# A change to a kernel

A Trainium2 kernel in raw Bass. Each change is traced through the code before it is run; then its result is given, and at the end why.

## The inputs

From the reference program:

~~~python
D_MODEL = 1024
BATCH = 1
SEQ = 512
DEPTH = 1
D_FF = 2816
FOX_HEADS = 8
FOX_HEAD_DIM = 64
FOX_WIDTH = FOX_HEADS * FOX_HEAD_DIM
Q_BLOCK = 128
GLA_HEADS = 4
GLA_DK = 64
GLA_DV = 128
GLA_KEY_WIDTH = GLA_HEADS * GLA_DK
GLA_VAL_WIDTH = GLA_HEADS * GLA_DV
GLA_GATE_RANK = 16
GLA_TAU = 16.0
GLA_CHUNK = 64
NORM_EPS = 1e-6
IN_SPLITS = [FOX_WIDTH, FOX_WIDTH, FOX_WIDTH, FOX_HEADS,
             GLA_KEY_WIDTH, GLA_KEY_WIDTH, GLA_VAL_WIDTH, GLA_GATE_RANK, GLA_VAL_WIDTH,
             D_MODEL, D_MODEL]
D_IN = sum(IN_SPLITS)
IN_OFFSETS = [sum(IN_SPLITS[:i + 1]) for i in range(len(IN_SPLITS) - 1)]
kernel_name = "hybrid_fox_gla_gated_macaron"
_drawn_inputs = setup_inputs
def setup_inputs(seed: int = 0) -> dict:
    key = jax.random.key(seed)
    ks = jax.random.split(key, 24)
    L = DEPTH
    def w(k, shape, fan_in):
        return jax.random.normal(k, shape, jnp.float32) * fan_in ** -0.5
    def gain(k, n):
        return 1.0 + 0.05 * jax.random.normal(k, (L, n), jnp.float32)
    return {
        "x": jax.random.normal(ks[0], (BATCH, SEQ, D_MODEL), jnp.float32),
        "ffn1_pre_g": gain(ks[1], D_MODEL),
        "ffn1_w_gate": w(ks[2], (L, D_MODEL, D_FF), D_MODEL),
        "ffn1_w_up": w(ks[3], (L, D_MODEL, D_FF), D_MODEL),
        "ffn1_w_down": w(ks[4], (L, D_FF, D_MODEL), D_FF),
        "ffn1_post_g": gain(ks[5], D_MODEL),
        "mix_pre_g": gain(ks[6], D_MODEL),
        "w_in": w(ks[7], (L, D_MODEL, D_IN), D_MODEL),
        "b_forget": 0.1 * jax.random.normal(ks[8], (L, FOX_HEADS), jnp.float32),
        "w_alpha_up": w(ks[9], (L, GLA_GATE_RANK, GLA_KEY_WIDTH), GLA_GATE_RANK),
        "b_alpha": 0.1 * jax.random.normal(ks[10], (L, GLA_KEY_WIDTH), jnp.float32),
        "gla_norm_g": gain(ks[11], GLA_VAL_WIDTH),
        "w_branch_fox": w(ks[12], (L, FOX_WIDTH, D_MODEL), FOX_WIDTH),
        "w_branch_gla": w(ks[13], (L, GLA_VAL_WIDTH, D_MODEL), GLA_VAL_WIDTH),
        "w_out": w(ks[14], (L, D_MODEL, D_MODEL), D_MODEL),
        "mix_post_g": gain(ks[15], D_MODEL),
        "ffn2_pre_g": gain(ks[16], D_MODEL),
        "ffn2_w_gate": w(ks[17], (L, D_MODEL, D_FF), D_MODEL),
        "ffn2_w_up": w(ks[18], (L, D_MODEL, D_FF), D_MODEL),
        "ffn2_w_down": w(ks[19], (L, D_FF, D_MODEL), D_FF),
        "ffn2_post_g": gain(ks[20], D_MODEL),
    }
def setup_inputs(seed=0):
    import zlib
    import numpy as np
    out = dict(_drawn_inputs(seed))
    spreads = {}
    factors = {'ffn2_post_g': 3.743}
    for name, (base, spread) in spreads.items():
        noise = np.random.default_rng([zlib.crc32(name.encode()), seed]).standard_normal(out[name].shape)
        drawn = base * np.exp(spread * noise) if base else spread * noise
        out[name] = __import__('jax').numpy.asarray(drawn.astype(out[name].dtype))
    for name, factor in factors.items():
        out[name] = (out[name] * factor).astype(out[name].dtype)
    return out
~~~

## The kernel

This version passes the check below. Parts that the changes do not touch are left out, as marked.

~~~python
from contextlib import ExitStack
import concourse.bass as bass
from concourse import mybir
F32 = mybir.dt.float32
F32R = mybir.dt.float32r
ACT = mybir.ActivationFunctionType
ALU = mybir.AluOpType
AX = mybir.AxisListType
P = 128
N = 512
D = 1024
FF = 2816
KD, KF, TT = D // P, FF // P, N // P
HALF = D // 2
UNIT = 1024
SLOTS = 4
EPS = 1e-6
FOX_H, FOX_D = 8, 64
GLA_H, GLA_DK, GLA_DV, CHUNK = 4, 64, 128, 64
RANK, TAU = 16, 16.0
NCH = N // CHUNK
widths = [FOX_H * FOX_D] * 3 + [FOX_H, GLA_H * GLA_DK, GLA_H * GLA_DK, GLA_H * GLA_DV, RANK, GLA_H * GLA_DV, D, D]
(C_FQ, C_FK, C_FV, C_FL, C_GQ, C_GK, C_GV, C_AL, C_GR, C_GF, C_GG) = [sum(widths[:i]) for i in range(11)]
SMALL = 48
ALR = 32
FFN_UNITS = 2 * KF + KF
U_FFN1 = 0
U_MIX = U_FFN1 + FFN_UNITS
(U_SMALL, U_FK, U_FQ, U_FV, U_GV, U_GQ, U_GK, U_GR, U_GATE, U_OUT, U_FFN2) = [
    U_MIX + x for x in (0, 1, 5, 9, 13, 17, 19, 21, 25, 49, 57)]
INPUT = U_GQ - U_MIX
FV_BANKS, GV_BANKS = (1, 2, 3, 4), (0, 5, 6, 7)
B_S, B_PT, B_OT, B_FILL, B_GLA = (1, 2), (3, 7), 0, 4, (5, 6)
U_END = U_FFN2 + FFN_UNITS
CROWS = 96 + FOX_H
MASKED = -1e30
T_Q, T_K, T_V, T_GV, T_GQ, T_GK, T_KST = 0, 4, 8, 12, 16, 18, 20
T_OG = (T_GK, T_GQ, T_GK + 1, T_GQ + 1)
T_GR = (T_Q, T_Q + 1, T_K, T_K + 1)
def slot(u):
    return u % SLOTS
def arrivals(u):
    return 16 * (u // SLOTS + 1)
A_FFN1, A_OUT, A_FFN2 = 0, KF, KF + KD
TILES = 2
PAIRS = 2
def macaron_layer(nc, x, g1pre, w1g, w1u, w1d, g1post, gmpre, w_in, b_forget, w_alpha, b_alpha,
                  gla_g, w_bf, w_bg, w_out, gmpost, g2pre, w2g, w2u, w2d, g2post, out):
    with ExitStack() as ctx:
        def sb(name, shape, dt=F32):
            return ctx.enter_context(nc.sbuf_tensor(name, shape, dt))
        def sem(name):
            return ctx.enter_context(nc.semaphore(name))
# ... lines 54 to 66 left out
        silu = scr[:, 0:1024].rearrange("p (b n) -> p b n", b=2)
        scaled = scr[:, 1024:2048]
        junk = scr[:, 2048:3072]
        normed = scr[:, 3072:5120].rearrange("p (b n) -> p b n", b=2)
        g_pre = scr[:, 5120:6144]
        g_post = scr[:, 6144:7168]
        probs = [scr[:, 0:P], scr[:, P:3 * P], scr[:, 6656:6656 + 3 * P], scr[:, 3 * P:7 * P]]
        probsT = scr[:, 1024:2048].rearrange("p (b n) -> p b n", b=2)
# ... lines 75 to 102 left out
        ve_pre = sb("ve_pre", [P, 12])
        rstd_post = sb("rstd_post", [P, 12])
        rstd_pre = sb("rstd_pre", [P, 12])
        neg_max = sb("neg_max", [P, 32])
# ... lines 107 to 109 left out
        bank = ctx.enter_context(nc.psum_tensor("bank", [P, 8, HALF], F32))
# ... lines 111 to 113 left out
        g_pre_in, g_post_in, w_al_in = sem("g_pre_in"), sem("g_post_in"), sem("w_al_in")
        second_in = [sem("second_in0"), sem("second_in1")]
        hi_ready, lo_ready, unit_used = sem("hi_ready"), sem("lo_ready"), sem("unit_used")
        a_hi_ready, a_lo_ready = sem("a_hi_ready"), sem("a_lo_ready")
        silu_ready, hidden_ready = sem("silu_ready"), sem("hidden_ready")
        y_done, post_ms, post_ve, post_rstd = sem("y_done"), sem("post_ms"), sem("post_ve"), sem("post_rstd")
        y_scaled, h_new = sem("y_scaled"), sem("h_new")
        pre_ms, pre_ve, pre_rstd = sem("pre_ms"), sem("pre_ve"), sem("pre_rstd")
        normed_ready, uT_ready, uT_hi, uT_lo = sem("normed_ready"), sem("uT_ready"), sem("uT_hi"), sem("uT_lo")
# ... lines 123 to 144 left out
        NS = len(steps)
# ... lines 146 to 150 left out
        def feature_bank(u):
            for first, banks in ((U_FK, (1, 2, 3, 4)), (U_FQ, (5, 6, 7, 0))):
                if first <= u < first + len(banks):
                    return banks[u - first]
        def y_tile(t):
            return bank[:, 2 * t:2 * t + 2, :]
        def uT_psum(t):
            return bank[:, 2 * t:2 * t + 2, :].rearrange("p b (k n) -> p (b k) n", k=KD // 2)
        def gain(g):
            return g.rearrange("(o n) -> o n", o=1).to_broadcast([P, D])
# ... lines 161 to 163 left out
        SLOTS_B = NS + 4
        FILL = {}
        for f in range(8):
            k = 0
            for n, count in enumerate((3, 3, 2) if f < 7 else (1, 1, 1, 1, 2, 2)):
                FILL[4 * f + n] = (f, range(k, k + count))
                k += count
        FILLED = {4 * f + 3 if f < 7 else 34: f for f in range(8)}
        def gbank(g):
            return bank[:, B_GLA[g % 2], :]
# ... lines 174 to 177 left out
        def kmajor(w, cols):
            return w[:, cols].rearrange("(k p) c -> p k c", p=P)
        block = ctx.enter_context(nc.Block())
        @block.sync
        def _(sp):
            def free(u, i=0):
                sp.wait_ge(lo_ready, i + (u - SLOTS + 1))
            def load(u, src, dst=None, i=0):
                free(u, i)
                dst = raw[:, slot(u), :] if dst is None else dst
                sp.dma_start(dst, src).then_inc(raw_in[slot(u)], 16)
            def tiles(u):
                return raw[:, slot(u), :].rearrange("p (k c) -> p k c", k=KD)
            def first_load(j):
                f = j // 2 * P
                sp.dma_start(tiles(j), kmajor((w1g, w1u)[j % 2], slice(f, f + P))).then_inc(raw_in[slot(j)], 16)
            def ffn_loads(u0, wg, wu, wd, peel):
                with sp.Fori(peel // 4, KF // 2) as i:
                    for j in range(4):
                        w = (wg, wu)[j % 2]
                        load(u0 + j, kmajor(w, bass.ds(i * 2 * P + (j // 2) * P, P)), tiles(u0 + j), i * 4)
                with sp.Fori(0, KF // 4) as i:
                    for j in range(4):
                        load(u0 + 2 * KF + j, wd[bass.ds(i * 4 * P + j * P, P), :], None, i * 4)
                for k in range(KF // 4 * 4, KF):
                    load(u0 + 2 * KF + k, wd[k * P:(k + 1) * P, :])
# ... lines 204 to 213 left out
            for u in range(U_FK, U_GATE):
                if u == U_FK + 3:
                    sp.wait_ge(y_scaled, TT)
                    sp.dma_start(w_al[ALR:ALR + RANK, :], w_alpha).then_inc(w_al_in, 16)
                if u in plain:
                    load(u, kmajor(w_in, slice(plain[u], plain[u] + P)), tiles(u))
                else:
                    first, col = (U_FV, C_FV) if u < U_GV else (U_GV, C_GV)
                    k = 2 * (u - first)
                    load(u, w_in[k * P:(k + 2) * P, col:col + N].rearrange("(k p) c -> p k c", p=P),
# ... lines 224 to 234 left out
            for k in range(KD):
                if k == 2:
                    free(U_OUT + k)
                    for c, arrived in ((0, raw_in[slot(U_OUT + k)]), (HALF, second_in[0])):
                        sp.dma_start(raw[:, slot(U_OUT + k), c:c + HALF],
                                     w_out[k * P:(k + 1) * P, c:c + HALF]).then_inc(arrived, 16)
                else:
                    load(U_OUT + k, w_out[k * P:(k + 1) * P, :])
            ffn_loads(U_FFN2, w2g, w2u, w2d, 0)
            for t in range(TT):
                sp.wait_ge(h_new, 8 + t + 1)
                sp.dma_start(out[t * P:(t + 1) * P, :], h[:, t, :]).then_inc(out_done, 16)
            sp.wait_ge(out_done, 16 * TT)
        @block.scalar
        def _(act):
# ... lines 250 to 255 left out
            def split(u, i=0, per=0, second=None):
                act.wait_ge(raw_in[slot(u)], i * (16 * per // SLOTS) + arrivals(u))
                if second is not None:
                    act.wait_ge(*second)
                if not isinstance(i, int) or u + per * i >= SLOTS:
                    act.wait_ge(unit_used, i * per + (u - SLOTS + 1))
                nc.scalar.activation(w_hi[:, slot(u), :], raw[:, slot(u), :], ACT.Copy).then_inc(hi_ready, 1)
            def split_a(u, tile):
                nc.scalar.activation(a_hi[:, slot(u), :], tile, ACT.Copy).then_inc(a_hi_ready, 1)
            squared = []
            def junk_free(mine, count):
                for last in squared:
                    act.wait_ge(*last)
                squared[:] = [(mine, count)]
            def pre_sq(q, t):
                if q < TT:
                    act.wait_ge(x_in[t], 16)
                else:
                    act.wait_ge(h_new, q - TT + 1)
                junk_free(pre_ms, q + 1)
                nc.scalar.activation(junk, h[:, t, :], ACT.Square, scale=D ** -0.5,
                                     accum_out=ms_pre[:, q:q + 1]).then_inc(pre_ms, 1)
            def post_sq(r, t, half):
                if t < TT - 1:
                    act.wait_ge(y_done, (TT - 1) * (r // TT) + t + 1)
                else:
                    act.wait_ge(unit_used, (U_MIX, U_FFN2, U_END)[r // TT])
                junk_free(post_ms, r + 1)
                nc.scalar.activation(junk, y_tile(t), ACT.Square, scale=(2 if half else 1) * D ** -0.5,
                                     accum_out=ms_post[:, r:r + 1]).then_inc(post_ms, 1)
            def uT_evac(q, t):
                act.wait_ge(uT_ready, q + 1)
                nc.scalar.activation(u_hi[:, :, t * P:(t + 1) * P], uT_psum(t), ACT.Copy).then_inc(uT_hi, 1)
            def boundary(b, u_next, small_next=False):
                r, q, half = TT * (b - 1), TT * b, b != 2
                if b == 3:
                    for t in range(TT):
                        post_sq(r + t, t, half)
                    return
                for t in range(2):
                    post_sq(r + t, t, half)
                    pre_sq(q + t, t)
                post_sq(r + 2, 2, half)
                uT_evac(q, 0)
                split(u_next, second=(second_in[0], 16) if small_next else None)
                uT_evac(q + 1, 1)
                post_sq(r + 3, 3, half)
                split(u_next + 1)
                pre_sq(q + 2, 2)
                split(u_next + 2)
                split(u_next + 3)
                pre_sq(q + 3, 3)
                uT_evac(q + 2, 2)
                uT_evac(q + 3, 3)
            def ffn(u0, layer, a0):
                def pair(i, down):
                    for j in range(4):
                        if j % 2 == 0:
                            act.wait_ge(unit_used, i * 4 + (u0 + j + 1))
                            nc.scalar.activation(silu[:, j // 2, :], bank[:, j, :], ACT.Silu).then_inc(silu_ready, 1)
                        split(u0 + j + 4, i, 4)
                        if down:
                            split_a(u0 + j + 4, arena[:, j, :])
# ... lines 319 to 329 left out
                    split(ud + k)
                    act.wait_ge(hidden_ready, PAIRS + layer * KF + k + 1)
                    split_a(ud + k, arena[:, k, :])
            pre_sq(0, 0)
            pre_sq(1, 1)
            uT_evac(0, 0)
            split(0)
            uT_evac(1, 1)
            pre_sq(2, 2)
            split(1)
            pre_sq(3, 3)
            split(2)
            split(3)
            uT_evac(2, 2)
            uT_evac(3, 3)
            ffn(U_FFN1, 0, A_FFN1)
            boundary(1, U_MIX, small_next=True)
            act.wait_ge(const_in, 16 * len(consts_dma))
            for s in range(INPUT):
                v = U_MIX + s
                act.wait_ge(unit_used, v + 1)
                if s == 0:
                    nc.scalar.activation(small[0:SMALL, :], bank[0:SMALL, 0, :], ACT.Identity,
                                         bias=bias_small[:, :]).then_inc(evac, 1)
                elif v in plain:
                    tile = T_K + v - U_FK if v < U_FQ else T_Q + v - U_FQ
                    nc.scalar.activation(arena[:, tile, :], bank[:, feature_bank(v), :], ACT.Copy,
                                         scale=1.0 if v < U_FQ else FOX_D ** -0.5).then_inc(evac, 1)
                elif v in (U_FV + 3, U_GV + 3):
                    for t in range(TT):
                        tile, banks = (T_V, FV_BANKS) if v < U_GV else (T_GV, GV_BANKS)
                        nc.scalar.activation(arena[:, tile + t, :], bank[:, banks[t], :],
                                             ACT.Copy).then_inc(evac, 1)
                if s == 1:
                    act.wait_ge(evac, 1)
                    nc.scalar.activation(fsum[0:FOX_H, :], small[0:FOX_H, :], ACT.Abs).then_inc(f_act, 1)
                    act.wait_ge(f_act, 1)
                    nc.scalar.activation(fsum[0:FOX_H, :], fsum[0:FOX_H, :], ACT.Exp, scale=-1.0).then_inc(f_act, 1)
                    act.wait_ge(f_act, 2)
                    nc.scalar.activation(fsum[0:FOX_H, :], fsum[0:FOX_H, :], ACT.Ln, bias=1.0).then_inc(f_act, 1)
                if s == 3:
                    for j in range(2):
                        act.wait_ge(z_ready, j + 1)
                        nc.scalar.activation(ga[:, j, :], bank[:, 6 + j, :], ACT.Identity,
                                             bias=bias_alpha[:, j:j + 1]).then_inc(z_out, 1)
                if s == 4:
                    act.wait_ge(z_out, 2)
                    nc.scalar.activation(gb, ga, ACT.Abs).then_inc(a_act, 1)
                    act.wait_ge(a_act, 1)
                    nc.scalar.activation(gb, gb, ACT.Exp, scale=-1.0).then_inc(a_act, 1)
                    act.wait_ge(a_act, 2)
                    nc.scalar.activation(gb, gb, ACT.Ln, bias=1.0).then_inc(a_act, 1)
                if s == 5:
                    act.wait_ge(a_dve, 2)
                    nc.scalar.activation(ga, gb, ACT.Exp, scale=1.0 / TAU).then_inc(a_act, 1)
                if s == 6:
                    act.wait_ge(a_dve, 3)
                    kst = arena[:, T_KST:T_KST + 2, :]
                    nc.scalar.activation(kst, kst, ACT.Exp, scale=1.0 / TAU).then_inc(a_act, 1)
                split(v + 4)
            for sl in range(SLOTS_B):
                if sl in FILLED:
                    f = FILLED[sl]
                    v = U_GQ + f
                    tile, scale = ((T_GQ + f, GLA_DK ** -0.5) if v < U_GK else (T_GK + v - U_GK, 1.0) if v < U_GR
                                   else (T_GR[v - U_GR], 1.0))
                    act.wait_ge(unit_used, v + 1)
                    if v >= U_GR:
                        act.wait_ge(scores_ready, 16)
                    nc.scalar.activation(arena[:, tile, :], bank[:, B_FILL, :], ACT.Copy, scale=scale).then_inc(evac, 1)
                if sl < NS:
                    hh, qb = steps[sl]
                    kend = (qb + 1) * P
                    act.wait_ge(max_ready, sl + 1)
                    if sl >= TT:
                        act.wait_ge(pt_ready, sl - TT + 1)
                    nc.scalar.activation(probs[qb], bank[:, B_S[sl % 2], 0:kend], ACT.Exp,
                                         bias=neg_max[:, sl:sl + 1],
                                         accum_out=rowsum[:, sl:sl + 1]).then_inc(exp_done, 1)
                if 2 <= sl < NS + 2:
                    s = sl - 2
                    kend = (steps[s][1] + 1) * P
                    act.wait_ge(pt_ready, s + 1)
                    if s >= 2:
                        act.wait_ge(pv_done, s - 1)
                    nc.scalar.activation(probsT[:, s % 2, 0:kend], bank[:, B_PT[s % 2], 0:kend],
                                         ACT.Copy).then_inc(pt_copied, 1)
                if sl >= 10 and (sl - 10) % 8 == 0:
                    p = (sl - 10) // 8
                    act.wait_ge(pv_done, 8 * p + 8)
                    nc.scalar.activation(of_hi[:, p, :], bank[:, B_OT, :], ACT.Copy).then_inc(fox_hi, 1)
                if sl == 9:
                    act.wait_ge(a_dve, 5)
                    nc.scalar.activation(ga, gb, ACT.Exp, scale=-1.0 / TAU).then_inc(a_act, 1)
                if sl in FILLED:
                    if v >= U_GR:
                        act.wait_ge(evac, 18 + f)
                        if v > U_GR:
                            act.wait_ge(gr_ready, v - U_GR)
                        nc.scalar.activation(gr_exp, arena[:, tile, :], ACT.Exp, scale=-1.0).then_inc(gr_e, 1)
                    split(v + 4, second=(second_in[0], 32) if v + 4 == U_GATE + 2 else None)
                for g in gla_slots.get(sl, ()):
                    kind, n = gla_steps[g]
                    if kind == "kst" and n == 1:
                        act.wait_ge(kst_ready, 2)
                        for i in range(2):
                            nc.scalar.activation(kst_tok[:, 2 * i:2 * i + 2, :].rearrange("p t f -> p (t f)"),
                                                 gbank(i), ACT.Copy).then_inc(kst_copied, 1)
                    if kind == "attn":
                        act.wait_ge(attn_ready, n + 1)
                        act.wait_ge(intra_zeroed, 1)
                        if n >= 2:
                            act.wait_ge(o_ready, n - 1)
                        src = gbank(g).rearrange("p (t c) -> p t c", t=TT)
                        for c in range(2):
                            rows = slice(c * CHUNK, (c + 1) * CHUNK)
                            nc.scalar.activation(intra[rows, n % 2, :, rows], src[rows, :, rows], ACT.Copy).then_inc(attn_copied, 1)
                    if kind == "o":
                        act.wait_ge(o_ready, n + 1)
                        nc.scalar.activation(msq[:, n, :], gbank(g), ACT.Square).then_inc(sq_ready, 1)
                    if kind == "ms":
                        act.wait_ge(gms_ready, n + 1)
                        nc.scalar.activation(msq[:, n, :], gbank(g), ACT.Copy).then_inc(ms_out, 1)
                if sl == NS + 2:
                    act.wait_ge(ms_out, GLA_H)
                    nc.scalar.activation(msq, msq, ACT.Ln, bias=eps_t[:, :]).then_inc(gla_act, 1)
                    act.wait_ge(gla_act, 1)
                    nc.scalar.activation(msq, msq, ACT.Exp, scale=-0.5).then_inc(gla_act, 1)
            for n in range(GLA_H):
                act.wait_ge(og_ready, n + 1)
                nc.scalar.activation(og_hi[:, n, :], arena[:, T_OG[n], :], ACT.Copy).then_inc(og_hi_ready, 1)
            act.wait_ge(pv_done, NS)
            def four_tiles(i, last):
                for m in range(4):
                    for j in range(3):
                        v = U_GATE + 3 * m + j
                        if j < 2:
                            act.wait_ge(unit_used, i * 12 + (v + 1))
                            nc.scalar.activation(sig[:, 2 * (m % 2) + j, :], bank[:, 4 * ((m + 1) % 2) + j, :],
                                                 ACT.Sigmoid).then_inc(gate_sig, 1)
                        elif last and m == 3:
                            act.wait_ge(fox_used, KD)
                            for k in range(4):
                                act.wait_ge(merged, TILES + k + 1)
                                split_a(U_OUT + k, arena[:, k, :])
                        k = 3 * m + j + 4
                        mm = k // 3
                        second = (second_in[mm % 2], i * 32 + 16 * (mm // 2 + 1 + (mm + 1) % 2)) if k % 3 == 2 else None
                        split(v + 4, i, 12, second)
            with act.Fori(0, KD // 4 - 1) as i:
                four_tiles(i, False)
            four_tiles(KD // 4 - 1, True)
            act.wait_ge(merged, TILES + KD)
            for k in range(4, KD):
                split(U_OUT + k)
                split_a(U_OUT + k, arena[:, k, :])
            boundary(2, U_FFN2)
            ffn(U_FFN2, 1, A_FFN2)
            boundary(3, None)
        @block.vector
        def _(dve):
            V = nc.vector
            def split(u, i=0, per=0):
                dve.wait_ge(hi_ready, i * per + (u + 1))
                V.tensor_tensor(w_lo[:, slot(u), :], raw[:, slot(u), :], w_hi[:, slot(u), :].bitcast(F32),
                                ALU.subtract).then_inc(lo_ready, 1)
            def split_a(a, u, tile, i=0):
                dve.wait_ge(a_hi_ready, i * 4 + (a + 1))
                V.tensor_tensor(a_lo[:, slot(u), :], tile, a_hi[:, slot(u), :].bitcast(F32),
                                ALU.subtract).then_inc(a_lo_ready, 1)
            def norm_in(q, t):
                dve.wait_ge(pre_rstd, q + 1)
                if t == 0:
                    dve.wait_ge(g_pre_in, 16 * (q // TT + 1))
                if q >= TT:
                    dve.wait_ge(h_new, q - TT + 1)
                if q >= 2:
                    dve.wait_ge(uT_ready, q - 1)
                V.scalar_tensor_tensor(normed[:, q % 2, :], h[:, t, :], rstd_pre[:, q:q + 1], g_pre,
                                       ALU.mult, ALU.mult).then_inc(normed_ready, 1)
            def uT_rest(q, t):
                dve.wait_ge(uT_hi, q + 1)
                cols = slice(t * P, (t + 1) * P)
                V.tensor_tensor(u_lo[:, :, cols], uT_psum(t), u_hi[:, :, cols].bitcast(F32),
                                ALU.subtract).then_inc(uT_lo, 1)
            def residual(r, t):
                dve.wait_ge(post_rstd, r + 1)
                if t == 0:
                    dve.wait_ge(g_post_in, 16 * (r // TT + 1))
                if r >= 1:
                    dve.wait_ge(h_new, r)
                V.scalar_tensor_tensor(scaled, y_tile(t), rstd_post[:, r:r + 1],
                                       g_post.rearrange("p (b n) -> p b n", b=2), ALU.mult, ALU.mult).then_inc(y_scaled, 1)
                dve.wait_ge(y_scaled, r + 1)
                V.tensor_tensor(h[:, t, :], h[:, t, :], scaled, ALU.add).then_inc(h_new, 1)
            def boundary(b, u_next):
                r, q = TT * (b - 1), TT * b
                if b == 3:
                    for t in range(TT):
                        residual(r + t, t)
                    return
                for t in range(2):
                    residual(r + t, t)
                    norm_in(q + t, t)
                uT_rest(q, 0)
                split(u_next)
                uT_rest(q + 1, 1)
                residual(r + 2, 2)
                split(u_next + 1)
                norm_in(q + 2, 2)
                residual(r + 3, 3)
                dve.wait_ge(lo_ready, u_next + 3)
                split(u_next + 3)
                norm_in(q + 3, 3)
                uT_rest(q + 2, 2)
                uT_rest(q + 3, 3)
            def ffn(u0, layer, a0):
                def pair(i, down):
                    for j in range(4):
                        if j % 2:
                            dve.wait_ge(unit_used, i * 4 + (u0 + j + 1))
                            dve.wait_ge(silu_ready, i * 2 + (layer * KF + j // 2 + 1))
                            f = (bass.ds(i * 2 + j // 2, 1))
                            V.tensor_tensor(arena[:, f, :], silu[:, j // 2, :].rearrange("p (o n) -> p o n", o=1),
                                            bank[:, j:j + 1, :], ALU.mult).then_inc(hidden_ready, 1)
                        split(u0 + j + 4, i, 4)
                        if down:
                            split_a(a0 + j, u0 + j + 4, arena[:, j, :])
                with dve.Fori(0, KF // 2 - 1) as i:
                    pair(i, False)
                dve.wait_ge(hidden_ready, PAIRS + layer * KF + 4)
                pair(KF // 2 - 1, True)
                ud = u0 + 2 * KF
                with dve.Fori(0, 4) as i:
                    for j in range(4):
                        split(ud + j + 4, i, 4)
                        dve.wait_ge(hidden_ready, i * 4 + (PAIRS + layer * KF + j + 5))
                        split_a(a0 + j + 4, ud + j + 4, arena[:, bass.ds(i * 4 + (j + 4), 1), :].rearrange("p o n -> p (o n)"), i)
                for k in (20, 21):
                    split(ud + k)
                    dve.wait_ge(hidden_ready, PAIRS + layer * KF + k + 1)
                    split_a(a0 + k, ud + k, arena[:, k, :])
            V.memset(bias_small[:, :], 0.0).then_inc(bias_set, 1)
            V.memset(ones[:, :], 1.0)
            V.memset(eps_t[:, :], EPS).then_inc(merged, TILES)
            V.memset(c_parts[:, :].bitcast(F32), 0.0)
            V.memset(mean_g[:, :], 1.0 / GLA_DV).then_inc(hidden_ready, PAIRS)
            dve.wait_ge(const_step, 10)
            V.tensor_copy(ident_r[:, :], ident[:, :])
            V.tensor_copy(causal[:, :], arena[:, 0, 0:P])
            V.tensor_copy(head_sel[:, :, :].rearrange("p h o -> p (h o)"), arena[0:CROWS, 1, 0:2 * FOX_H]).then_inc(consts, 1)
            norm_in(0, 0)
            norm_in(1, 1)
            uT_rest(0, 0)
            split(0)
            uT_rest(1, 1)
            norm_in(2, 2)
            split(1)
            norm_in(3, 3)
            split(2)
            split(3)
            uT_rest(2, 2)
            uT_rest(3, 3)
            ffn(U_FFN1, 0, A_FFN1)
            boundary(1, U_MIX)
            for s in range(INPUT):
                v = U_MIX + s
                if s == 1:
                    dve.wait_ge(f_act, 3)
                    V.scalar_tensor_tensor(fsum[0:FOX_H, :], small[0:FOX_H, :], 0.0, fsum[0:FOX_H, :],
                                           ALU.min, ALU.subtract).then_inc(f_dve, 1)
                    dve.wait_ge(f_dve, 1)
                    V.tensor_tensor_scan(cum[0:FOX_H, :], ones[0:FOX_H, 0:1].to_broadcast([FOX_H, N]), fsum[0:FOX_H, :],
                                         0.0, ALU.mult, ALU.add).then_inc(f_dve, 1)
                    dve.wait_ge(f_dve, 2)
                    for r in (0, 64):
                        last = V.tensor_copy(c_parts[r:r + FOX_H, :], cum[0:FOX_H, :])
                    last.then_inc(f_dve, 1)
                    dve.wait_ge(f_dve, 3)
                    for r in (32, 96):
                        last = V.tensor_tensor(c_parts[r:r + FOX_H, :], cum[0:FOX_H, :], c_parts[0:FOX_H, :].bitcast(F32),
                                               ALU.subtract)
                    last.then_inc(f_dve, 1)
                    dve.wait_ge(f_dve, 4)
                    V.tensor_scalar(c_neg[:, :], c_parts[:, :].bitcast(F32), -1.0, None, ALU.mult).then_inc(c_ready, 1)
                if s == 4:
                    dve.wait_ge(a_act, 3)
                    V.scalar_tensor_tensor(ga, ga, 0.0, gb, ALU.min, ALU.subtract).then_inc(a_dve, 1)
                    dve.wait_ge(a_dve, 1)
                    for j in range(2):
                        for n in range(NCH):
                            cols = slice(n * CHUNK, (n + 1) * CHUNK)
                            last = V.tensor_tensor_scan(gb[:, j, cols], ones[:, 0:1].to_broadcast([P, CHUNK]), ga[:, j, cols],
                                                        0.0, ALU.mult, ALU.add)
                    last.then_inc(a_dve, 1)
                if s == 5:
                    dve.wait_ge(a_dve, 2)
                    for j in range(2):
                        bj = gb[:, j, :].rearrange("p (n c) -> p n c", n=NCH)
                        last = V.tensor_tensor(arena[:, T_KST + j, :].rearrange("p (n c) -> p n c", n=NCH),
                                               bj[:, :, CHUNK - 1:CHUNK].to_broadcast([P, NCH, CHUNK]), bj, ALU.subtract)
                    last.then_inc(a_dve, 1)
                    dve.wait_ge(a_act, 4)
                    ends = ga.rearrange("p j (n c) -> p j n c", n=NCH)[:, :, :, CHUNK - 1]
                    V.tensor_copy(decay[:, :, :], ends).then_inc(a_dve, 1)
                split(v + 4)
            for sl in range(SLOTS_B):
                if sl < NS:
                    kend = (steps[sl][1] + 1) * P
                    dve.wait_ge(scores_ready, sl + 1)
                    V.tensor_reduce(neg_max[:, sl:sl + 1], bank[:, B_S[sl % 2], 0:kend], AX.X, ALU.max,
                                    negate=True).then_inc(max_ready, 1)
                if 1 <= sl <= NS:
                    s = sl - 1
                    dve.wait_ge(exp_done, s + 1)
                    V.reciprocal(rinv[:, s:s + 1], rowsum[:, s:s + 1]).then_inc(rinv_ready, 1)
                    dve.wait_ge(rinv_ready, s + 1)
                    V.tensor_scalar(probs[steps[s][1]], probs[steps[s][1]], rinv[:, s:s + 1], None,
                                    ALU.mult).then_inc(probs_ready, 1)
                for g in gla_slots.get(sl - 1, ()):
                    kind, n = gla_steps[g]
                    if kind == "kv" and n % 2:
                        j = n // 2
                        dve.wait_ge(kv_ready, n + 1)
                        if j:
                            dve.wait_ge(o_ready, 2)
                        for c in range(NCH - 1):
                            kv = gbank(g - 1 + c % 2)[:, (c // 2) * GLA_DV:(c // 2 + 1) * GLA_DV]
                            if c == 0:
                                V.tensor_copy(state[:, 1, :], kv).then_inc(state_ready, 1)
                            else:
                                dve.wait_ge(state_ready, j * (NCH - 1) + c)
                                V.scalar_tensor_tensor(state[:, c + 1, :], state[:, c, :], decay[:, j, c:c + 1],
                                                       kv, ALU.mult, ALU.add).then_inc(state_ready, 1)
                if sl >= 10 and (sl - 10) % 8 == 0:
                    p = (sl - 10) // 8
                    dve.wait_ge(fox_hi, p + 1)
                    V.tensor_tensor(of_lo[:, p, :], bank[:, B_OT, :], of_hi[:, p, :].bitcast(F32),
                                    ALU.subtract).then_inc(fox_lo, 1)
                if sl == 8:
                    dve.wait_ge(evac, 19)
                    qin = arena[:, T_GQ:T_GQ + 2, :]
                    V.tensor_tensor(qin, qin, ga, ALU.mult).then_inc(a_dve, 1)
                if sl == 16:
                    dve.wait_ge(evac, 21)
                    dve.wait_ge(a_act, 6)
                    kin, kst = arena[:, T_GK:T_GK + 2, :], arena[:, T_KST:T_KST + 2, :]
                    V.tensor_tensor(kst, kst, kin, ALU.mult).then_inc(a_dve, 1)
                    V.tensor_tensor(kin, kin, ga, ALU.mult).then_inc(a_dve, 1)
                if sl in FILLED:
                    split(U_GQ + FILLED[sl] + 4)
                if sl - 1 in FILLED and FILLED[sl - 1] >= 4:
                    n = FILLED[sl - 1] - 4
                    dve.wait_ge(gr_e, n + 1)
                    V.tensor_scalar(gr_exp, gr_exp, 1.0, None, ALU.add).then_inc(gr_step, 1)
                    dve.wait_ge(gr_step, 2 * n + 1)
                    V.reciprocal(gr_exp, gr_exp).then_inc(gr_step, 1)
                    dve.wait_ge(gr_step, 2 * n + 2)
                    gr = arena[:, T_GR[n], :]
                    V.tensor_tensor(gr, gr, gr_exp, ALU.mult).then_inc(gr_ready, 1)
                if sl in gated_slots:
                    n = gated_slots[sl]
                    dve.wait_ge(gr_ready, n + 1)
                    dve.wait_ge(on_ready, n + 1)
                    tile = arena[:, T_OG[n], :]
                    V.tensor_tensor(tile, tile, arena[:, T_GR[n], :], ALU.mult).then_inc(og_raw, 1)
                for g in gla_slots.get(sl, ()):
                    kind, n = gla_steps[g]
                    if kind == "o":
                        dve.wait_ge(sq_ready, n + 1)
                        V.tensor_scalar(arena[:, T_OG[n], :], gbank(g), gn[:, n:n + 1], None, ALU.mult).then_inc(on_ready, 1)
            for n in range(GLA_H + 1):
                if n < GLA_H:
                    tile = arena[:, T_OG[n], :]
                    dve.wait_ge(og_raw, n + 1)
                    dve.wait_ge(gla_act, 2)
                    V.tensor_tensor(tile, tile, msq[:, n, :], ALU.mult).then_inc(og_ready, 1)
                if n:
                    dve.wait_ge(og_hi_ready, n)
                    V.tensor_tensor(og_lo[:, n - 1, :], arena[:, T_OG[n - 1], :], og_hi[:, n - 1, :].bitcast(F32),
                                    ALU.subtract).then_inc(og_lo_ready, 1)
            def four_tiles(i, last):
                for m in range(4):
# ... lines 713 to 721 left out
                    dve.wait_ge(gate_sig, i * 8 + (2 * m + 2))
                    dve.wait_ge(unit_used, i * 12 + (v + 3))
                    V.tensor_tensor(part[:, s0:s0 + 2, :], sig[:, s0:s0 + 2, :], bank[:, b0 + 2:b0 + 4, :],
                                    ALU.mult).then_inc(gate_mul, 1)
                    dve.wait_ge(gate_mul, i * 4 + (m + 1))
                    V.tensor_tensor(arena[:, bass.ds(i * 4 + m, 1), :], part[:, s0:s0 + 1, :], part[:, s0 + 1:s0 + 2, :],
                                    ALU.add).then_inc(merged, 1)
                    split(v + 6, i, 12)
            with dve.Fori(0, KD // 4 - 1) as i:
# ... lines 731 to 733 left out
            for k in range(4, KD):
                split(U_OUT + k)
                split_a(A_OUT + k, U_OUT + k, arena[:, k, :])
            boundary(2, U_FFN2)
            ffn(U_FFN2, 1, A_FFN2)
            boundary(3, None)
        @block.tensor
        def _(pe):
            mm = nc.tensor.matmul
            def weights(u, i=0, per=0):
                pe.wait_ge(lo_ready, i * per + (u + 1))
            def feature_product(u, dst, k_tiles=range(KD), rhs_hi=u_hi, rhs_lo=u_lo, k0=0, k1=KD - 1):
                for k in k_tiles:
                    w = slice(k * P, (k + 1) * P)
                    mm(dst, w_hi[:, slot(u), w], rhs_hi[:, k - k0, :], start=k == k0, stop=False)
                    mm(dst, w_hi[:, slot(u), w], rhs_lo[:, k - k0, :], start=False, stop=False)
                    last = mm(dst, w_lo[:, slot(u), w], rhs_hi[:, k - k0, :], start=False, stop=k == k1)
                return last
            def token_product(u, t, first, final):
                s, toks = slot(u), slice(t * P, (t + 1) * P)
                for a, w in ((a_hi, w_hi), (a_hi, w_lo), (a_lo, w_hi)):
                    for c in range(2):
                        last = mm(bank[:, 2 * t + c, :], a[:, s, toks], w[:, s, c * HALF:(c + 1) * HALF],
                                  start=first and a is a_hi and w is w_hi, stop=final and a is a_lo)
                return last
            def transposes(q, t):
                pe.wait_ge(normed_ready, q + 1)
                for k in range(KD):
                    last = nc.tensor.transpose(bank[:, 2 * t + k // 4, (k % 4) * P:(k % 4 + 1) * P],
                                               normed[:, q % 2, k * P:(k + 1) * P], ident[:, :])
                last.then_inc(uT_ready, 1)
            def last_units(b, u0, a0):
                q = TT * b
                for t in range(TT):
                    for k in range(4):
# ... lines 769 to 772 left out
                        if t == TT - 1:
                            last.then_inc(unit_used, 1)
                            if k == 1 and b < 3:
                                transposes(q + 1, 1)
                    if t < TT - 1:
                        last.then_inc(y_done, 1)
                    if b < 3 and t == 2:
                        transposes(q, 0)
            def first_units(b, u0, small_first=False):
                q = TT * b
                def part(j, t0, t1, final=False):
                    toks, s = slice(t0 * P, t1 * P), slot(u0 + j)
                    m = SMALL if small_first and j == 0 else P
                    if t0 == 0:
                        weights(u0 + j)
# ... lines 788 to 793 left out
                    if final:
                        last.then_inc(unit_used, 1)
                pe.wait_ge(uT_lo, q + 2)
                part(0, 0, 2)
# ... lines 798 to 805 left out
            def ffn(u0, layer, a0, b):
                first_units(b - 1, u0)
                with pe.Fori(1, KF // 2) as i:
                    for j in range(4):
                        if j % 2 == 0:
                            pe.wait_ge(hidden_ready, i * 2 + (layer * KF + j // 2 + 1))
                        weights(u0 + j, i, 4)
                        feature_product(u0 + j, bank[:, j, :]).then_inc(unit_used, 1)
                ud = u0 + 2 * KF
                def down(k, i=0, first=False):
                    weights(ud + k, i, 4)
                    pe.wait_ge(a_lo_ready, i * 4 + (a0 + k + 1))
                    for n, t in enumerate((0, 2, 3, 1)):
                        if first and t < 2:
                            pe.wait_ge(hidden_ready, PAIRS + layer * KF + KF - 1 + t)
                        last = token_product(ud + k, t, first, False)
                    last.then_inc(unit_used, 1)
                for k in range(4):
                    down(k, first=k == 0)
# ... lines 825 to 833 left out
            ffn(U_FFN1, 0, A_FFN1, 1)
            first_units(1, U_MIX, small_first=True)
            pe.wait_ge(evac, 1)
            pe.wait_ge(w_al_in, 16)
# ... lines 838 to 841 left out
            for s in range(4, INPUT):
                v = U_MIX + s
                weights(v)
                if v in bank_evac:
# ... lines 846 to 848 left out
                if v in plain:
                    last = feature_product(v, bank[:, feature_bank(v), :])
                else:
                    first, banks = (U_FV, FV_BANKS) if v < U_GV else (U_GV, GV_BANKS)
                    for kk in range(2):
                        k = 2 * (v - first) + kk
                        w = slice(kk * HALF, (kk + 1) * HALF)
                        for t in range(TT):
# ... lines 857 to 860 left out
                            last = mm(dst, u_lo[:, k, toks], w_hi[:, slot(v), w], start=False, stop=k == KD - 1)
                last.then_inc(unit_used, 1)
            pe.wait_ge(evac, 13)
            pe.wait_ge(c_ready, 1)
# ... lines 865 to 867 left out
            for sl in range(SLOTS_B):
# ... lines 869 to 880 left out
                if sl in FILL:
                    f, k_tiles = FILL[sl]
                    if k_tiles[0] == 0:
                        weights(U_GQ + f)
                        pe.wait_ge(evac, INPUT + f if f else 13)
                    last = feature_product(U_GQ + f, bank[:, B_FILL, :], k_tiles)
                    if k_tiles[-1] == KD - 1:
                        last.then_inc(unit_used, 1)
                for g in gla_slots.get(sl, ()):
                    kind, n = gla_steps[g]
# ... lines 891 to 963 left out
            with pe.Fori(0, KD // 4) as i:
                for m in range(4):
# ... lines 966 to 969 left out
                    for j in range(2):
                        weights(v + j, i, 12)
                        feature_product(v + j, bank[:, b0 + j, :]).then_inc(unit_used, 1)
                    weights(v + 2, i, 12)
                    pe.wait_ge(fox_lo, FOX_H // 2)
                    feature_product(v + 2, bank[:, b0 + 2, :], range(4), of_hi, of_lo, 0, 3).then_inc(fox_used, 1)
                    pe.wait_ge(og_lo_ready, GLA_H)
                    feature_product(v + 2, bank[:, b0 + 3, :], range(4, 8), og_hi, og_lo, 4, 7).then_inc(unit_used, 1)
            for k in range(4):
                weights(U_OUT + k)
                pe.wait_ge(a_lo_ready, A_OUT + k + 1)
                for t in (2, 3, 0, 1):
                    if k == 0:
                        pe.wait_ge(merged, TILES + (KD - 1 if t >= 2 else KD))
                    last = token_product(U_OUT + k, t, k == 0, False)
                last.then_inc(unit_used, 1)
            last_units(2, U_OUT + 4, A_OUT + 4)
            ffn(U_FFN2, 1, A_FFN2, 3)
        @block.gpsimd
        def _(pool):
            G = nc.gpsimd
            G.dma_start(g_pre, gain(g1pre)).then_inc(g_pre_in, 16)
            G.dma_start(g_post, gain(g1post)).then_inc(g_post_in, 16)
            G.memset(half_neg[:, :], -0.5).then_inc(const_step, 1)
            G.memset(ident[:, :], 0.0).then_inc(const_step, 1)
# ... lines 995 to 1008 left out
            def rsqrt(arrived, n, ms, ve, rstd, stepped, ready, eps):
                pool.wait_ge(arrived, n + 1)
                c = slice(n, n + 1)
                G.tensor_scalar(ve[:, c], ms[:, c], eps, None, ALU.add).then_inc(stepped, 1)
                pool.wait_ge(stepped, n + 1)
                G.tensor_tensor(rstd[:, c], ve[:, c], half_neg[:, :], ALU.pow).then_inc(ready, 1)
            def pre(n):
                rsqrt(pre_ms, n, ms_pre, ve_pre, rstd_pre, pre_ve, pre_rstd, EPS)
            def post(n, half):
                rsqrt(post_ms, n, ms_post, ve_post, rstd_post, post_ve, post_rstd, 4 * EPS if half else EPS)
            def between(b, half, u_next):
                for t in range(TT):
                    post(TT * b + t, half)
                    if t != 2:
                        if t == 3:
                            pre(TT * (b + 1) + 2)
                            u = u_next + 2
                            pool.wait_ge(hi_ready, u + 1)
                            pool.wait_ge(lo_ready, u)
                            G.tensor_tensor(w_lo[:, slot(u), :], raw[:, slot(u), :], w_hi[:, slot(u), :].bitcast(F32),
                                            ALU.subtract).then_inc(lo_ready, 1)
                        pre(TT * (b + 1) + t)
# ... lines 1031 to 1033 left out
            G.dma_start(g_pre, gain(gmpre)).then_inc(g_pre_in, 16)
            between(0, True, U_MIX)
            pool.wait_ge(c_ready, 1)
            G.memset(scr[:, 2048:3072], 0.0).then_inc(intra_zeroed, 1)
# ... lines 1038 to 1046 left out
            G.dma_start(g_pre, gain(g2pre)).then_inc(g_pre_in, 16)
            G.dma_start(g_post, gain(gmpost)).then_inc(g_post_in, 16)
            between(1, False, U_FFN2)
            pool.wait_ge(y_scaled, 2 * TT)
            G.dma_start(g_post, gain(g2post)).then_inc(g_post_in, 16)
            for t in range(TT):
                post(2 * TT + t, True)
_INS = ["x", "ffn1_pre_g", "ffn1_w_gate", "ffn1_w_up", "ffn1_w_down", "ffn1_post_g", "mix_pre_g", "w_in",
        "b_forget", "w_alpha_up", "b_alpha", "gla_norm_g", "w_branch_fox", "w_branch_gla", "w_out",
        "mix_post_g", "ffn2_pre_g", "ffn2_w_gate", "ffn2_w_up", "ffn2_w_down", "ffn2_post_g"]
def kernel(**inputs):
# ... lines 1058 to 1062 left out
    for name in _INS:
        a = np.ascontiguousarray(inputs[name])[0]
        arrays[f"in_{name}"] = a
        args.append(nc.dram_tensor(f"in_{name}", a.shape, mybir.dt.from_np(a.dtype), kind="ExternalInput").ap())
    out = nc.dram_tensor("out", (N, D), F32, kind="ExternalOutput").ap()
# ... lines 1068 to 1071 left out
~~~

## The check

Each version is built for the chip and then run in the instruction-level simulator with its race detector on. The run must end, and the outputs must be finite and agree with the reference within bounds. A version can fail by a data race, a semaphore race, a deadlock, NaN or inf, wrong values, a read of memory that it has not written, or a refusal by the build. The simulator fills memory that was never written with NaN and refuses most reads of bytes that still belong to an earlier tile.

## Change 1, to the kernel above

~~~diff
--- before.py
+++ after.py
@@ -512,16 +512,22 @@
                 cols = slice(t * P, (t + 1) * P)
                 V.tensor_tensor(u_lo[:, :, cols], uT_psum(t), u_hi[:, :, cols].bitcast(F32),
                                 ALU.subtract).then_inc(uT_lo, 1)
-            def residual(r, t):
-                dve.wait_ge(post_rstd, r + 1)
+            def with_gain(r, t):
+                if t < TT - 1:
+                    dve.wait_ge(y_done, (TT - 1) * (r // TT) + t + 1)
+                else:
+                    dve.wait_ge(unit_used, (U_MIX, U_FFN2, U_END)[r // TT])
                 if t == 0:
                     dve.wait_ge(g_post_in, 16 * (r // TT + 1))
                 if r >= 1:
                     dve.wait_ge(h_new, r)
-                V.scalar_tensor_tensor(scaled, y_tile(t), rstd_post[:, r:r + 1],
-                                       g_post.rearrange("p (b n) -> p b n", b=2), ALU.mult, ALU.mult).then_inc(y_scaled, 1)
+                V.tensor_tensor(scaled, y_tile(t), g_post.rearrange("p (b n) -> p b n", b=2), ALU.mult).then_inc(y_scaled, 1)
+            def residual(r, t):
+                with_gain(r, t)
                 dve.wait_ge(y_scaled, r + 1)
-                V.tensor_tensor(h[:, t, :], h[:, t, :], scaled, ALU.add).then_inc(h_new, 1)
+                dve.wait_ge(post_rstd, r + 1)
+                V.scalar_tensor_tensor(h[:, t, :], scaled, rstd_post[:, r:r + 1], h[:, t, :],
+                                       ALU.mult, ALU.add).then_inc(h_new, 1)
             def boundary(b, u_next):
                 r, q = TT * (b - 1), TT * b
                 if b == 3:
~~~

### Trace

1. Hunk, in order:
   - The `post_rstd` wait leaves the head of `residual`.
   - The new `with_gain(r, t)` waits on `y_done` or `unit_used`, then on `g_post_in` and `h_new`. It writes `scaled = y_tile(t) * g_post` by `tensor_tensor` and increments `y_scaled`.
   - `residual` then waits on `y_scaled` and `post_rstd`, and writes `h = scaled * rstd + h` by `scalar_tensor_tensor`.
   - Touched: PSUM banks 2t and 2t+1, `scaled`, `g_post`, `rstd_post`, `h`. Increment counts are unchanged.

2. Operands.
   - The first operation has one PSUM input `[P,2,512]` and one SBUF input viewed as `[P,2,512]`, with an fp32 output of 1024 elements, the same shapes as the old operation. A Vector instruction may take one PSUM tensor input, and this one has exactly one.
   - The second has `scaled` and `h[:, t, :]` in SBUF, both from partition 0, with a `[P,1]` fp32 scalar also from partition 0. No quadrants differ. Legal.

3. Arithmetic. Before: `(y*rstd)*g + h`. Now: `(y*g)*rstd + h`. This differs by rounding only. `rstd_post` has 12 columns, r runs 0..11, and each column is written once by `post(n, half)`. The values hold.

4. Do the new waits have the right numbers?
   - r=0, t=0: `y_done` >= 1. r=2, t=2: 3. r=3, t=3: `unit_used` >= U_MIX = 66.
   - r=4, t=0: `3*1+0+1` = 4. r=11, t=3: U_END.
   - `last_units` increments `y_done` for t=0..2 only, three per call, and the t=3 products carry `unit_used`. ACT's `post_sq` waits on the same values, so the matmul data has landed before either read.

5. Is `scaled` overwritten while still read? `with_gain(r)` waits `h_new >= r`, which the reader of trip r-1 raises on completion. At r=1 it waits 1, at r=11 it waits 11. For r=4, `scr[:, 1024:2048]` also serves `probsT`. Its transposed probabilities feed the fox output, and the gated units that use that output precede `y_done` 4. Closed.

6. `g_post` reload: pool waits `y_scaled` >= 8 before loading `g2post`, and `y_scaled` is still raised by the operation that reads `g_post`. The wait at `t == 0` for 16, 32, 48 remains. Ordered.

7. What did the removed early wait carry? `post_rstd >= r+1` is raised by pool after `pool.wait_ge(arrived, n + 1)` on `post_ms`, and `post_ms` is raised by ACT's `activation(junk, y_tile(t), ACT.Square, ...)`. The old DVE read of `y_tile(t)` therefore started after ACT's read had completed. Now that wait stands after `with_gain`. Does anything else order the two reads?
   - r=0, t=0: ACT waits `y_done >= 1`, then `junk_free(post_ms, 1)`, whose awaited earlier square is `pre_sq(3, 3)` from the start of the kernel. DVE waits `y_done >= 1` and `g_post_in >= 16`, a DMA issued at kernel start; there is no `h_new` wait at r=0.
   - Both engines have finished their `split_a` of the last down unit, because PE needs it before tile 0 is finished. Both are released by the same increment.
   - ACT reads banks 0 and 1 on all 128 partitions, and DVE reads the same banks and partitions. Each streams 1024 elements, so the spans of roughly a microsecond overlap.

8. Is a pair of reads a fault? The Trainium skill's PSUM page says two different engines on one bank × quadrant at once raise `PSUM_COLLISION`, ScalarE read with VectorE read included, and that colliding reads mostly return wrong data. The kernel elsewhere orders such pairs: in the `"o"` step, DVE waits `sq_ready` before reading `gbank(g)`, though its operation uses nothing from that square. `uT_rest` likewise waits `uT_hi`.

9. Middle and last trips.
   - r=1: DVE waits `h_new >= 1`, and ACT's square for tile 1 follows `pre_sq(q, 0)`. `norm_in(q, 0)` orders DVE after pool's `pre_rstd`, not after ACT's second square, so banks 2 and 3 are unordered too.
   - r=8, t=0 repeats trip 0 with `y_done` 7. For r=11, both wait U_END; DVE also waits `h_new >= 11`, which does not cover ACT's square of tile 3.

10. Can PE overwrite a bank while ACT squares it? The printed `transposes` wait on `normed_ready`, which needs `h_new` and so `post_rstd`. Part of `first_units` is left out, and nothing is claimed from it.

11. Deadlock: `post_rstd` depends on ACT and pool, neither of which needs the current `y_scaled` or `h_new` for the same r. At r=1, ACT needs `h_new` 1, which DVE has already produced. No cycle.

12. Weighing: values, counts, operands and progress hold. The fault met first is the unordered pair of reads of banks 0 and 1 at r=0, ACT square against DVE gain product, released together on essentially every schedule. The forecast is a PSUM bank conflict. The remaining doubt is whether the detector reports read against read.

Verdict before the run: it fails with a data race (chance of passing: 10 in 100).

### Result

The version failed with a data race.

~~~text
PsumBankConflict: PSUM bank conflict (core 0): DVE READ(bank) and the earlier Activation READ(bank) both use PSUM bank 0, partitions 0-31, and nothing orders them: the earlier instruction is Activation instruction #122 and engine DVE is only synchronized with Activation instructions through #121.
Prior Instruction I-610 : ACT Activation wait:S[pre_ms]>=4 out=[dt.float32@scr_set+2048:[[7168, 128], [1, 1024]], dt.float32@ms_post_set:[[12, 128], [1, 1]]] in=[dt.float32@bank_set:[[4096, 128], [1, 1024]], 0, 0.0625, 0] func=ActivationFunctionType.Square  update:S[post_ms]++1
Current Instruction I-1616 : DVE TensorTensor wait:S[g_post_in]>=16 out=[dt.float32@scr_set+1024:[[7168, 128], [1, 1024]]] in=[dt.float32@bank_set:[[4096, 128], [1, 1024]], dt.float32@scr_set+6144:[[7168, 128], [1, 1024]]] op=AluOpType.mult  update:S[y_scaled]++1
~~~

## Trying a fix

Step 7 found this fault: I-610 is ACT's square of tile 0, raising `post_ms`; I-1616 is DVE's gain product on `bank` 0, partitions 0-31. DVE's knowledge stops at Activation #121; the unordered square is #122. A `post_ms` wait in `with_gain` orders every trip.

~~~diff
--- before.py
+++ after.py
@@ -514,4 +514,5 @@
                                 ALU.subtract).then_inc(uT_lo, 1)
             def with_gain(r, t):
+                dve.wait_ge(post_ms, r + 1)
                 if t < TT - 1:
                     dve.wait_ge(y_done, (TT - 1) * (r // TT) + t + 1)
~~~

ACT raises `post_ms` to r + 1 when the square of the same tile completes, so DVE's PSUM read follows it on all twelve trips. The old `post_rstd` wait already required that square, so no new cycle arises. Only ACT raises the semaphore, in trip order, so the count is sound. The gain product still precedes `post_rstd`. The small remaining risk is an ordering in left-out lines that relied on pool's earlier signal. Chance of passing: 94 in 100.

The patched version passed the check.

The run confirms that the added wait removes the reported conflict and that no other fault shows; the patched version was not run on a chip. It cures the fault. It gives up overlapping the gain product with ACT's square of the same tile, while the product still need not wait for pool's rsqrt. The `y_done`/`unit_used` branch that stays is redundant, since `post_sq` already waits for those counts. "Only ACT raises the semaphore" holds for the printed lines; for the left-out ones it is a guess.

## Why change 1 failed

The deciding rule is on the Trainium skill's PSUM page: two engines on one bank and quadrant at once collide, a ScalarE read with a VectorE read included, which raises `PSUM_COLLISION` and mostly returns wrong data. Before the change, `dve.wait_ge(post_rstd, r + 1)` protected these lines, because pool raises `post_rstd` only after its wait for ACT's square. A chip would be harmed whenever the reads overlap; not run there.

The trace in hindsight. Step 7 decided it, and step 8 supplied the read-with-read rule; both hold. The doubt left in step 12, whether the detector reports read against read, is settled: it does. The further unordered pairs in step 9 (r=1, r=8, r=11) follow from the printed waits, but the message reports only the first; the wait for `post_ms` at `r + 1` in the patched version covers each of them. Step 7's remark on the last down unit leans partly on left-out lines, and the finding does not need it.

To carry over. When a wait is moved below a PSUM read, follow its semaphore back through every engine it passed and list what it ordered besides its own data. A read of the same bank and quadrant by another engine counts, since ScalarE and VectorE reads collide too.
